# A change to a kernel

A Trainium2 kernel in raw Bass. Each change is traced through the code before it is run; then its result is given, and at the end why.

## The inputs

From the reference program:

~~~python
D_MODEL = 1024
BATCH = 1
SEQ = 512
DEPTH = 2
CHUNK = 64
Q_BLOCK = 128
MEM_LEN = 256
MLA_HEADS = 8
QK_NOPE_DIM = 64
QK_ROPE_DIM = 32
V_HEAD_DIM = 64
Q_LORA_RANK = 256
KV_LORA_RANK = 256
MLA_WIDTH = MLA_HEADS * V_HEAD_DIM
CONV_WIDTH = D_MODEL - MLA_WIDTH
CONV_TAPS = 31
IN_COLS = Q_LORA_RANK + KV_LORA_RANK + QK_ROPE_DIM + 2 * CONV_WIDTH
XA_HEADS = 4
XA_HEAD_DIM = D_MODEL // XA_HEADS
FFN_HIDDEN = ((8 * D_MODEL + 3 * 256 - 1) // (3 * 256)) * 256
ALPHA = (2.0 * DEPTH) ** 0.25
BETA = (8.0 * DEPTH) ** -0.25
ROPE_BASE = 10000.0
LN_EPS = 1e-5
RMS_EPS = 1e-6
DEPTH_2 = 1
HEAD_DIM = 64
ATTN_PAIRS = ((128, 1), (512, 4), (2048, 16))
ATTN_GROUPS = 3
ATTN_HEADS_PER_GROUP = 8
ATTN_BLOCK = 64
ROPE_THETA = 10000.0
RET_HEADS = 8
RET_QK_DIM = 64
RET_V_DIM = 128
RET_CHUNK = 128
MOE_GROUPS = 8
MOE_EXPERTS_PER_GROUP = 8
MOE_N_EXPERTS = MOE_GROUPS * MOE_EXPERTS_PER_GROUP
MOE_TOP_K = 2
MOE_HIDDEN = 512
MOE_BLOCK = 128
NORM_EPS = 1e-6
def setup_inputs(seed=0):
    out = dict(first_inputs(seed))
    for name, value in second_inputs(seed + 1).items():
        if name != "x":
            out[name + "_2"] = value
    return out
def setup_inputs(seed=0):
    import zlib
    import numpy as np
    out = dict(_drawn_inputs(seed))
    spreads = {}
    factors = {'mix_b_in': 4.368,
     'mla_q_norm': 8.0,
     'mla_kv_norm': 8.0,
     'conv_dw_b': 3.391,
     'conv_norm_g': 4.239,
     'conv_norm_b': 5.552,
     'norm_mix_w_2': 2.918,
     'b_branch_gate_2': 8.0,
     'ret_gn_w_2': 5.31,
     'norm_moe_w_2': 2.952,
     'moe_b_group_2': 6.906,
     'moe_b_expert_2': 7.187,
     'norm_final_w_2': 2.786}
    for name, (base, spread) in spreads.items():
        noise = np.random.default_rng([zlib.crc32(name.encode()), seed]).standard_normal(out[name].shape)
        drawn = base * np.exp(spread * noise) if base else spread * noise
        out[name] = jnp.asarray(drawn.astype(out[name].dtype))
    for name, factor in factors.items():
        out[name] = (out[name] * factor).astype(out[name].dtype)
    return out
~~~

## The kernel

This version passes the check below. Parts that the changes do not touch are left out, as marked.

~~~python
from contextlib import ExitStack, nullcontext
import numpy as np
import concourse.bass as bass
from concourse import mybir
F32 = mybir.dt.float32
F32R = mybir.dt.float32r
I32 = mybir.dt.int32
BF16 = mybir.dt.bfloat16
F16 = mybir.dt.float16
ALU = mybir.AluOpType
ACT = mybir.ActivationFunctionType
AX = mybir.AxisListType
P = 128
S = 512
NT = S // P
D = 1024
KD = D // P
DEPTH = 2
BANK = 512
MEM = 256
MT = MEM // P
HEADS, NOPE, ROPE, VDIM = 8, 64, 32, 64
# ... lines 23 to 29 left out
XHD = D // XH
# ... lines 31 to 36 left out
AH, AHD, NG = 8, 64, 3
# ... lines 38 to 40 left out
GROUPS, PER_GROUP = 8, 8
EXPERTS = GROUPS * PER_GROUP
EH = 512
CAP = 64
MORE = (2 * S - CAP) // CAP
BLOCKS = EXPERTS + MORE
NEG = -1.0e30
FAR = 1024.0
VCOLS = NG * P
PC_LAYER = 1 + 2 * CT + 4 + CT * TAPS + 3 * CT
PC_KR, PC_UA, PC_UG, PC_QN, PC_W = 0, 1, 1 + CT, 1 + 2 * CT, 5 + 2 * CT
# ... lines 52 to 58 stand in the diff
STAGES = ("setup", "mixer0", "cross0", "ffn0", "mixer1", "cross1", "ffn1", "attention", "retention", "merge",
          "router", "experts", "more", "combine")
LANES = ("tensor", "scalar", "vector", "gpsimd")
class Nothing:
    def then_inc(self, semaphore, by):
        return self
class Lane:
    def __init__(self, net, name, engine):
        self.net, self.name, self.engine = net, name, engine
        self.seen, self.count, self.stage, self.latest, self.cursor = {}, 0, None, (None, 0), 0
    def begin(self, stage):
        self.stage, self.count = stage, 0
    def wait_ge(self, semaphore, value):
        if value and self.seen.get(semaphore, 0) < value:
            self.seen[semaphore] = value
            if self.engine is not None:
                self.engine.wait_ge(self.net.handles[semaphore], value)
    def tick(self, *mark):
        semaphore = f"{self.stage}_{self.name}_done"
        self.count += 1
        self.latest = (semaphore, self.count)
        self.net.note(mark, self.latest)
        return self.net.handles.get(semaphore), 1
# ... lines 82 to 87 left out
    def own(self):
        return self.latest
    def matmul(self, *a, **k):
        return self.engine.matmul(*a, **k) if self.engine is not None else Nothing()
# ... lines 92 to 99 left out
    def tensor_tensor(self, *a, **k):
        return self.engine.tensor_tensor(*a, **k) if self.engine is not None else Nothing()
    def scalar_tensor_tensor(self, *a, **k):
        return self.engine.scalar_tensor_tensor(*a, **k) if self.engine is not None else Nothing()
# ... lines 104 to 128 left out
    def take(self, e, *product):
        n, mark = self.free.pop(0)
        if mark is not None:
            e.wait_ge(*self.net.at(*mark))
        self.net.bank_of[product] = n
        return self.net.psum[n]
    def give(self, product, *mark):
        self.free.append((self.net.bank_of[product], mark))
class Net:
# ... lines 138 to 150 left out
    def at(self, *mark):
        return self.marks.get(mark, (None, 0)) if self.counting else self.marks[mark]
    def bank(self, *product):
        return self.psum[self.bank_of[product]] if product in self.bank_of or not self.counting else self.psum[0]
# ... lines 155 to 166 left out
        at = (self.nc.sbuf_base + 31) // 32 * 32
# ... lines 168 to 171 left out
    def rounded(self, x):
        return bass.AP(self.twins[x.tensor.name], x.offset, x.ap)
# ... lines 174 to 178 left out
        at = self.work_at + 4 * self.taken
# ... lines 180 to 192 left out
    def memory(self):
# ... lines 194 to 196 left out
        self.x_tok = self.sb("x_tok", [P, NT, D])
# ... lines 198 to 202 left out
        self.cols = self.sb("cols", [P, PC_ALL])
        self.gain, self.shift = self.norm_room[:, 0:D], self.norm_room[:, D:2 * D]
        self.stat = self.sb("stat", [P, NT, 2, 6])
        self.mean_var = self.sb("mean_var", [P, NT, 2])
        self.root = self.sb("root", [P, NT, 8])
# ... lines 208 to 215 left out
        self.xT = self.sb_twin("xT", [P, KD, S])
# ... lines 217 to 337 left out
        W = GROUPS + EXPERTS
        carve_from(ret_at)
        self.hn_low, self.hn_high = carve("hn_low", NT, D, twin=True), carve("hn_high", NT, D, twin=True)
# ... lines 341 to 343 left out
        self.tri, self.ones = carve("tri", P), carve("ones", P)
        self.router_w = carve("router_w", KD, W)
        self.router_b = carve("router_b", W)
        self.down8, self.iota64 = carve("down8", 8), carve("iota64", EXPERTS)
        self.logits = carve("logits", NT, W)
# ... lines 349 to 352 left out
        self.both, self.rank, self.wide = (carve(n, NT, EXPERTS) for n in ("both", "rank", "wide"))
        self.local, self.from_far = carve("local", NT, EXPERTS), carve("from_far", EXPERTS)
# ... lines 355 to 361 left out
        self.chosen = [carve(f"chosen{j}", NT, 2, CAP, twin=True) for j in range(2)]
# ... lines 363 to 457 left out
    def add_slot(self, name, slot, *marks):
        self.slots.append((name, slot, marks))
# ... lines 460 to 472 left out
    def split_high(self, e, n):
        before = self.split_rank[n] - 3
# ... lines 475 to 477 left out
        e.activation(self.rounded(self.piece_high(n)), self.piece_flat(n), ACT.Copy).then_inc(*e.tick("high", n))
    def split_low(self, e, n):
# ... lines 480 to 482 left out
        e.tensor_tensor(self.rounded(flat), flat, self.rounded(self.piece_high(n)).bitcast(F32),
                        ALU.subtract).then_inc(*e.tick("split", n))
# ... lines 485 to 516 left out
    def product(self, e, out, lhs, rhs, kt, first=True, last=True):
        for k in range(kt):
# ... lines 519 to 524 left out
            for n, (x, y) in enumerate(terms):
                ins = e.matmul(out, x, y, start=(first and k == 0 and n == 0),
                               stop=(last and k == kt - 1 and n == len(terms) - 1))
        return ins
    def transposes(self, e, bank, blocks, width=P, lo=0):
        for j, block in enumerate(blocks):
            ins = e.transpose(bank[:, j * width:(j + 1) * width], block, self.ident[lo:lo + width, lo:lo + width])
        return ins
# ... lines 533 to 535 left out
        at = slice(half * S // 2, (half + 1) * S // 2)
        return lambda k: (self.xT[:, k, at], self.xT_low[:, k, at])
    def two_by_halves_pe(self, e, n, banks, key, marks):
        for half in range(2):
            for c in range(2):
# ... lines 541 to 544 left out
                ins = self.product(e, banks[c][:, half * S // 2:(half + 1) * S // 2], self.piece_cols(n, c * P, P),
                                   self.x_half(half), KD)
                ins.then_inc(*(e.tick(*marks[c]) if half else e.tick()))
# ... lines 548 to 575 left out
    def load_norm(self, e, key, g, b, *before):
        if before:
            e.wait_ge(*self.at(*before))
        gain, shift = self.norm_params(key)
        e.dma_start(gain[:, :], g.partition_broadcast(P)).then_inc(*e.lands("norm_param_loads", key, "gain"))
        if b is not None:
            e.dma_start(shift[:, :], b.partition_broadcast(P)).then_inc(*e.lands("norm_param_loads", key, "shift"))
    def root_dve(self, e, i, n, var, scale, eps, *mark):
        e.tensor_scalar(self.root[:, i, 0:n], var, scale, eps, ALU.mult, ALU.add).then_inc(*e.tick("arg", *mark))
    def root_pool(self, e, i, n, *mark):
# ... lines 586 to 588 left out
        e.tensor_tensor(r, r, self.power[:, 0:n], ALU.pow).then_inc(*e.tick("root", *mark))
    def out_tile_pe(self, e, key, kt, lhs, lhs_ready, half, k0, n, i):
        rows = self.piece_rows(n)
        last = k0 + rows == kt
        bank = self.psum[self.bank_of[key, half, i]] if k0 else self.banks.take(e, key, half, i)
# ... lines 594 to 596 left out
        self.product(e, bank[:, :], lambda k: lhs(k0 + k, i), self.piece_cols(n, 0, BANK), rows,
                     first=(k0 == 0), last=last).then_inc(*e.tick(key, "sum", half, i, k0))
# ... lines 599 to 634 left out
    def project_out_dve(self, e, key, label, kt, scale, normed, x_from, after=None, begun=0, late=0):
        pieces = 2 * len(range(0, kt, SLOT // BANK))
        first = max(pieces // 2, 3 if normed else 0)
# ... lines 638 to 649 left out
    def norm_dve(self, e, key, i):
        x = self.x_tok[:, i, :]
        gain, shift = self.norm_params(key)
# ... lines 653 to 740 left out
        bank = self.banks.take(e, "q_turn", layer, g)
# ... lines 742 to 749 left out
        bank = self.banks.take(e, "q_swap", layer, g)
# ... lines 751 to 754 left out
    def pair_pe(self, e, layer, h):
        bank = self.banks.take(e, "q", layer, h // 2)
        cols = slice(h * NOPE, (h + 2) * NOPE)
        self.product(e, bank[:, :], lambda k: self.up_q[:, k, cols], lambda k: self.cT[:, k, :], 2).then_inc(
            *e.tick("pe", "q", layer, h // 2))
        bank = self.banks.take(e, "k", layer, h // 2)
# ... lines 761 to 803 left out
    def mixer_pe(self, e, layer):
        e.begin(f"mixer{layer}")
        l, banks, at = layer, self.banks, self.at
# ... lines 807 to 844 left out
        bank = banks.take(e, "kr_swap", l)
# ... lines 846 to 864 left out
        for i in range(NT):
# ... lines 866 to 869 left out
            for k in range(2):
                ins = e.matmul(bank[:, :], self.cT[:, 2 + k, i * P:(i + 1) * P], self.up_kv[:, k, HEADS * NOPE:], start=(k == 0), stop=(k == 1))
# ... lines 872 to 874 left out
        for n in range(len(steps) + 3):
# ... lines 876 to 912 left out
            if 3 <= n:
# ... lines 914 to 917 left out
                bank, row = self.bank("y", l, h // 2), (h % 2) * VDIM
                e.wait_ge(*at("pT", l, n - 3))
                e.wait_ge(*at("v_tok", l, NT - 1))
                for j in range(i + 1):
                    ins = e.matmul(bank[row:row + VDIM, i * P:(i + 1) * P],
# ... lines 923 to 927 left out
        bank = self.banks.take(e, "zT", layer, i)
# ... lines 929 to 933 left out
    def half_keys_pe(self, e, layer, u):
# ... lines 935 to 943 left out
        cols = self.piece_cols(n, c % 2 * P, P)
# ... lines 945 to 950 left out
    def half_values_pe(self, e, layer, u):
# ... lines 952 to 960 left out
        cols = self.piece_cols(n, 0, 2 * P)
        self.product(e, self.bank("mem_v", layer, q, m)[:, 0:2 * P],
                     lambda k: self.memT[:, k0 + k, m * P:(m + 1) * P], lambda k: cols(k0 + k), KD // 2,
                     first=(k0 == 0), last=(k0 > 0)).then_inc(*e.tick("pe", "mem_v", layer, q, m, k0))
# ... lines 965 to 990 left out
        l, at = layer, self.at
# ... lines 992 to 1077 left out
        l, at = layer, self.at
# ... lines 1079 to 1158 left out
        bank = self.bank("zT", layer, i)
# ... lines 1160 to 1197 left out
    def cross_pe(self, e, layer):
        e.begin(f"cross{layer}")
        l, banks, at = layer, self.banks, self.at
# ... lines 1201 to 1212 left out
        for j in range(KD // 2):
            n = self.pe_piece(e, "cross query")
            both = (2 * j, 2 * j + 1)
# ... lines 1216 to 1233 left out
        for n in range(len(steps) + 3):
            if n < len(steps):
# ... lines 1236 to 1241 left out
                for k in range(2):
                    ins = e.matmul(bank[:, 0:MEM], self.qT[:, 2 * h + k, i * P:(i + 1) * P], self.mem_kT[:, 2 * h + k, :],
# ... lines 1244 to 1254 left out
            if 3 <= n and (n - 3) % NT == NT - 1:
                h = (n - 3) // NT
                for v in range(2):
# ... lines 1258 to 1260 left out
                    for m in range(MT):
                        ins = e.matmul(bank[:, :], self.mem_v[:, m, h * XHD + v * P:h * XHD + (v + 1) * P],
# ... lines 1263 to 1275 left out
        l, at, a = layer, self.at, self.a
# ... lines 1277 to 1322 left out
        l, at = layer, self.at
# ... lines 1324 to 1382 left out
    def ffn_pe(self, e, layer):
        e.begin(f"ffn{layer}")
        l, banks = layer, self.banks
        for part, f0, f1 in (("a", 0, FH), ("b", FH, FT)):
            for f in range(f0, f1, 2):
                both = range(f, min(f + 2, f1))
# ... lines 1389 to 1416 left out
        banks = [self.banks.take(e, "a_qk", 0, n) for n in range(2)]
# ... lines 1418 to 1456 left out
    def ffn_act(self, e, layer):
        e.begin(f"ffn{layer}")
        l, at, a = layer, self.at, self.a
        for part, f0, f1 in (("a", 0, FH), ("b", FH, FT)):
            for f in range(f0, f1, 2):
                both = range(f, min(f + 2, f1))
# ... lines 1463 to 1487 left out
    def ffn_dve(self, e, layer):
        e.begin(f"ffn{layer}")
        l, at = layer, self.at
        for part, f0, f1 in (("a", 0, FH), ("b", FH, FT)):
            for f in range(f0, f1, 2):
                both = range(f, min(f + 2, f1))
# ... lines 1494 to 1533 left out
    def square_act(self, e, i, out_row, key, *ready):
        for mark in ready:
            e.wait_ge(*self.at(*mark))
        e.activation(out_row, self.x_tok[:, i, :], ACT.Square, accum_out=self.small[:, 40 + i:41 + i]).then_inc(
            *e.tick(key, "squared", i))
    def rms_dve(self, e, i, out_row, gain, key, loaded, apart=1):
        self.rms_arg_dve(e, i, key)
        self.rms_row_dve(e, i, out_row, gain, key, loaded, apart)
    def rms_arg_dve(self, e, i, key):
        e.wait_ge(*self.at(key, "squared", i))
        self.root_dve(e, i, 1, self.small[:, 40 + i:41 + i], 1.0 / D, RMS_EPS, key, i)
    def rms_row_dve(self, e, i, out_row, gain, key, loaded, apart=1):
        e.wait_ge(*self.at("root", key, i))
        e.wait_ge(*self.at(*loaded))
        x = self.x_tok[:, i, :]
        if apart > 1:
            out_row = out_row.rearrange("p (t a) -> p t a", t=apart)
            x, gain = (v.rearrange("p (a t) -> p t a", t=apart) for v in (x, gain))
        e.scalar_tensor_tensor(out=out_row, in0=x, scalar=self.root[:, i, 0:1], in1=gain,
                               op0=ALU.mult, op1=ALU.mult).then_inc(*e.tick(key, "rms", i))
# ... lines 1554 to 1560 left out
        bank = self.bank("a_qk", pair, n)
# ... lines 1562 to 1577 left out
    def item_pe(self, e, pair, item):
# ... lines 1579 to 1594 left out
        bank, x = self.banks.take(e, "a_v", pair, n), self.x_tile(n)
        for part, piece in enumerate(self.held):
            rows = self.piece_rows(piece)
            e.wait_ge(*self.piece_ready(piece))
            ins = self.product(e, bank[:, 0:VCOLS], lambda k: x(part * rows + k), self.piece_cols(piece, 0, VCOLS), rows,
                               first=(part == 0), last=(part == 1))
            if part == 0 and n == NT - 1:
                ins.then_inc(*e.tick())
                self.release(e, piece)
        ins.then_inc(*e.tick("pe", "a_v", pair, n))
# ... lines 1605 to 1648 left out
    def attention_pe(self, e):
# ... lines 1650 to 1653 left out
        for n in range(len(steps) + 1):
            first, second, others = self.items_beside(n)
# ... lines 1656 to 1676 left out
    def scores_pe(self, e, n, pair, r):
# ... lines 1678 to 1684 left out
        for g in (1, 2):
            for hh, lo in enumerate(heads):
                ins = e.matmul(far[hh][:, (g - 1) * P:g * P], q[lo, g, mine], k_[lo, g, mine], start=True, stop=True)
        ins.then_inc(*e.tick("pe", "a_s", n))
# ... lines 1689 to 1698 left out
        bank = self.banks.take(e, "apT", n, 2)
# ... lines 1700 to 1702 left out
    def results_pe(self, e, n, pair, r):
        v = self.vs[pair % 2]
        bank = self.banks.take(e, "ay", pair) if r == 0 else self.bank("ay", pair)
# ... lines 1706 to 1709 left out
        for j, (g, tile) in enumerate(tiles):
            for hh in range(2):
                lo = hh * AHD
                ins = e.matmul(bank[lo:lo + AHD, r * P:(r + 1) * P], v[:, tile, g * P + lo:g * P + lo + AHD],
                               self.aprobsT[hh][:, j, :], start=(j == 0), stop=(j == 5))
        ins.then_inc(*e.tick("pe", "ay", n))
# ... lines 1716 to 1719 left out
    def attention_act(self, e):
        e.begin("attention")
        a, at = self.a, self.at
# ... lines 1723 to 1729 left out
        for n in range(len(steps) + 1):
            first, second, others = self.items_beside(n)
# ... lines 1732 to 1758 left out
        at = 4 * ((2 * n + hh) % 4)
# ... lines 1760 to 1772 left out
    def attention_dve(self, e):
# ... lines 1774 to 1777 left out
        for n in range(len(steps)):
            first, second, others = self.items_beside(n)
# ... lines 1780 to 1818 left out
    def tokens_by_pe(self, e, label, done):
        for half in range(2):
            for i in range(NT):
                self.banks.take(e, label, half, i)
            for k0 in (0, KD // 2):
                n = self.pe_piece(e, label)
                for i in range(NT):
                    e.wait_ge(*self.piece_ready(n))
                    self.product(e, self.bank(label, half, i)[:, :], lambda k: self.x_tile(i)(k0 + k),
                                 self.piece_cols(n, 0, BANK), KD // 2, first=(k0 == 0), last=(k0 > 0)).then_inc(
# ... lines 1829 to 1834 left out
        bank = self.banks.take(e, "rs", h, j)
# ... lines 1836 to 1841 left out
    def retention_pe(self, e):
        e.begin("retention")
        banks, at = self.banks, self.at
# ... lines 1845 to 1859 left out
        for h in range(RH):
# ... lines 1861 to 1866 left out
            for i in range(NT):
# ... lines 1868 to 1871 left out
                for j in range(NT):
                    ins = e.matmul(bank[:, i * P:(i + 1) * P], self.weigh[(4 * h + j) % 7][:, i * P:(i + 1) * P],
                                   self.v_r[h // 4][:, j, h % 4 * RV:(h % 4 + 1) * RV], start=(j == 0), stop=(j == NT - 1))
                ins.then_inc(*e.tick("pe", "ro", h, i))
# ... lines 1876 to 1880 left out
    def retention_act(self, e):
        e.begin("retention")
        a, at = self.a, self.at
# ... lines 1884 to 1924 left out
        for h in range(RH):
            for i in self.first_turns(h):
                self.rows_to_T_act(e, "y_retT", i, self.y_retT, parts=(0,))
            e.wait_ge(*at("root", "r", h))
            for i in range(NT):
                dst = self.y_ret[:, i, h * RV:(h + 1) * RV]
                e.wait_ge(*at("r_centered", h, i))
                e.activation(dst, dst, ACT.Copy, scale=self.root[:, h % 4, i:i + 1]).then_inc(*e.tick("r_out", h, i))
# ... lines 1933 to 1947 left out
        own = self.table(h)[:, (NT - 1) * P:NT * P]
# ... lines 1949 to 1951 left out
        at = (NT - 1 - j) * P
# ... lines 1953 to 1958 left out
    def retention_dve(self, e):
        e.begin("retention")
        at = self.at
# ... lines 1962 to 1968 left out
        e.tensor_scalar(e_, u_, 1.0, None, ALU.is_equal).then_inc(*e.tick())
# ... lines 1970 to 1981 left out
        e.scalar_tensor_tensor(out=self.lg, in0=d_, scalar=0.0, in1=l_, op0=ALU.min, op1=ALU.subtract).then_inc(
            *e.tick("lg"))
        for half in range(2):
            self.dve_piece(e, "retention gate")
            self.dve_piece(e, "retention gate")
            for i in range(NT):
                dst = self.y_ret[:, i, half * BANK:(half + 1) * BANK]
                e.wait_ge(*at("r_gate", half, i))
                e.wait_ge(*at("ret_norm", "gain"))
                e.tensor_tensor(dst, dst, self.gain[:, half * BANK:(half + 1) * BANK], ALU.mult).then_inc(
# ... lines 1992 to 2023 left out
        for h in range(RH):
# ... lines 2025 to 2037 left out
            rt = self.root[:, h % 4, 0:NT]
# ... lines 2039 to 2042 left out
            for i in range(NT):
                dst = self.y_ret[:, i, h * RV:(h + 1) * RV]
                e.scalar_tensor_tensor(out=dst, in0=bank[:, i * P:(i + 1) * P], scalar=self.mean_var[:, i, 0:1], in1=dst,
                                       op0=ALU.subtract, op1=ALU.mult).then_inc(*e.tick("r_centered", h, i))
# ... lines 2047 to 2050 left out
    def retention_pool(self, e):
        e.begin("retention")
        parts = MORE * CAP // 8
# ... lines 2054 to 2057 left out
        e.dma_start(self.y_slots[EXPERTS * CAP:, :].rearrange("(p r) d -> p r d", r=8),
                    self.shift[0:parts, :].unsqueeze(1).broadcast_to([parts, 8, D])).then_inc(
# ... lines 2060 to 2067 left out
        for h in range(RH):
            rt = self.root[:, h % 4, 0:NT]
            e.wait_ge(*self.at("arg", "r", h))
            e.wait_ge(*e.own())
            e.tensor_tensor(rt, rt, self.power[:, 0:NT], ALU.pow).then_inc(*e.tick("root", "r", h))
# ... lines 2073 to 2076 left out
    def merge_pe(self, e):
        e.begin("merge")
        banks, at = self.banks, self.at
        y_of = {"attention": (lambda k: (self.y_attT[:, k, :], self.y_attT_low[k]), NT, [("ay_split", pair) for pair in range(4)]),
                "retention": (lambda k: (self.y_retT[:, k, :], self.y_retT_low[:, k, :]), KD, self.x_marks("y_retT"))}
        for c0, branch in self.merge_groups():
# ... lines 2083 to 2095 left out
            for c in (c0, c0 + 1):
                bank = banks.take(e, "m_branch", branch, c)
                e.wait_ge(*self.piece_ready(n))
                for mark in ready:
                    e.wait_ge(*at(*mark))
                self.product(e, bank[:, :], self.piece_cols(n, (c - c0) * P, P), y_, kt).then_inc(
                    *e.tick("pe", "m_branch", branch, c))
# ... lines 2103 to 2112 stand in the diff
    def merge_act(self, e):
        e.begin("merge")
        at = self.at
        for c0, branch in self.merge_groups():
            self.act_piece(e, f"{branch}'s gate")
            for c in (c0, c0 + 1):
                at_ = PC_GATE + (KD if branch == "retention" else 0) + c
# ... lines 2120 to 2123 left out
                e.activation(self.merge_gate(c, branch), self.bank("m_gate", branch, c)[:, :], ACT.Sigmoid,
                             bias=self.cols[:, at_:at_ + 1]).then_inc(*e.tick("m_gate", branch, c))
# ... lines 2126 to 2133 left out
        self.load_norm(e, "moe_norm", self.a["norm_moe_w_2"][0], None, "r_gained", 1, NT - 1)
        self.project_out_act(e, "mixer out", KD)
    def merge_dve(self, e):
        e.begin("merge")
        at = self.at
        for c0, branch in self.merge_groups():
# ... lines 2140 to 2150 left out
            if branch == "retention":
                for c in (c0, c0 + 1):
                    low = self.mT_low[:, c, :]
                    b0, b1 = (self.merge_gate(c, b).rearrange("p (r a) -> p r a", r=DIL) for b in ("attention", "retention"))
                    e.wait_ge(*e.own())
                    e.tensor_tensor(low.rearrange("p (a r) -> p r a", r=DIL), b0, b1, ALU.add).then_inc(
                        *e.tick("m_sum", c))
# ... lines 2158 to 2186 stand in the diff
            ins = e.matmul(bank[:, n * EXPERTS:NT * EXPERTS], self.ones, both[:, 0:(NT - n) * EXPERTS], start=False,
# ... lines 2188 to 2204 stand in the diff
        e.begin("router")
# ... lines 2206 to 2227 stand in the diff
        for b in (0, 4):
            e.wait_ge(*self.at("pe", "hnT", i, b))
            e.activation(self.xT[:, b:b + 4, i * P:(i + 1) * P],
                         self.bank("hnT", i, b)[:, :].rearrange("p (j c) -> p j c", j=4), ACT.Copy).then_inc(
                *e.tick("hnT", i, b))
    def router_pool(self, e):
        e.begin("router")
        e.wait_ge(*self.at("m_sum", KD - 1))
        e.wait_ge(*e.own())
        e.memset(self.ones, 1.0).then_inc(*e.tick("ones"))
        for i in range(NT):
            self.root_pool(e, i, 1, "moe_norm", i)
    def first_best(self, e, out, scores, best):
        down = self.down8.unsqueeze(1).broadcast_to([P, NT, 8])
# ... lines 2242 to 2245 left out
        e.tensor_tensor(self.t8, scores, best.unsqueeze(2).broadcast_to([P, NT, 8]), ALU.is_equal).then_inc(*e.tick())
# ... lines 2247 to 2251 left out
        e.tensor_tensor(out, down, top.unsqueeze(2).broadcast_to([P, NT, 8]), ALU.is_equal).then_inc(*e.tick())
    def row(self, x, n):
        return x.unsqueeze(1).broadcast_to([P, NT, n])
    def router_dve(self, e):
        e.begin("router")
        at = self.at
        W = GROUPS + EXPERTS
        logits, oh_g, ohs, wide = self.logits, self.oh_g, self.ohs, self.wide
# ... lines 2260 to 2270 stand in the diff
                        logits[:, :, GROUPS:].rearrange("p i (g e) -> p i e g", g=GROUPS),
                        oh_g.unsqueeze(2).broadcast_to([P, NT, PER_GROUP, GROUPS]), ALU.mult).then_inc(*e.tick())
        s8 = self.s8
        e.wait_ge(*e.own())
        e.tensor_reduce(s8.rearrange("p i e -> p (i e)"), wide.rearrange("p i (e g) -> p (i e) g", e=PER_GROUP), AX.X,
# ... lines 2276 to 2279 left out
        self.first_best(e, ohs[1], s8, m2)
        e.wait_ge(*e.own())
        e.tensor_tensor(self.t8, ohs[0], ohs[1], ALU.add).then_inc(*e.tick())
        e.wait_ge(*e.own())
# ... lines 2284 to 2293 stand in the diff
        gmax, m1, m2, d_ = self.v4[0], self.v4[3], self.v4[4], self.v4[5]
        e.tensor_tensor(self.g8, self.logits[:, :, 0:GROUPS], gmax.unsqueeze(2).broadcast_to([P, NT, 8]),
                        ALU.subtract).then_inc(*e.tick("g8"))
        e.tensor_tensor(d_, m2, m1, ALU.subtract).then_inc(*e.tick("apart"))
        e.tensor_copy(rank.rearrange("p i e -> p (i e)"), self.bank("rank")[:, 0:NT * EXPERTS]).then_inc(
            *e.tick("rank_copied"))
        count = self.bank("count")[:, 0:EXPERTS]
        e.wait_ge(*at("pe", "count"))
        e.tensor_scalar(extra, count, float(CAP), None, ALU.is_gt).then_inc(*e.tick())
        for m in range(2, S // CAP):
            e.wait_ge(*e.own())
            e.scalar_tensor_tensor(out=extra, in0=count, scalar=float(m * CAP), in1=extra, op0=ALU.is_gt,
                                   op1=ALU.add).then_inc(*(e.tick("counted") if m == S // CAP - 1 else e.tick()))
        e.wait_ge(*e.own())
        e.wait_ge(*at("ones"))
        e.tensor_tensor_scan(ends, self.ones[:, 0:EXPERTS], extra, 0.0, ALU.mult, ALU.add).then_inc(*e.tick())
        e.wait_ge(*e.own())
        e.tensor_tensor(self.begins, ends, extra, ALU.subtract).then_inc(*e.tick())
        e.wait_ge(*e.own())
        e.tensor_tensor(self.e15, ends.unsqueeze(1).broadcast_to([P, MORE, EXPERTS]),
                        self.iota64[:, 0:MORE].unsqueeze(2).broadcast_to([P, MORE, EXPERTS]), ALU.is_le).then_inc(*e.tick())
# ... lines 2315 to 2323 left out
        at = self.at
# ... lines 2325 to 2337 left out
    def slots_dve(self, e, n):
# ... lines 2339 to 2341 left out
        e.tensor_tensor(pick.rearrange("p i (g e) -> p i g e", g=GROUPS),
                        self.oh_g.unsqueeze(3).broadcast_to([P, NT, GROUPS, PER_GROUP]),
                        self.ohs[n].unsqueeze(2).broadcast_to([P, NT, GROUPS, PER_GROUP]), ALU.mult).then_inc(*e.tick())
        for out, by in ((rk, self.rank), (ex, self.row(self.iota64, EXPERTS)), (bg, self.row(self.begins, EXPERTS))):
# ... lines 2346 to 2350 left out
        e.tensor_scalar(fl, rk, float(CAP), None, ALU.is_ge).then_inc(*e.tick())
        e.wait_ge(*e.own())
        e.scalar_tensor_tensor(out=bg, in0=bg, scalar=float(EXPERTS - 1), in1=ex, op0=ALU.add,
                               op1=ALU.subtract).then_inc(*e.tick())
# ... lines 2355 to 2359 left out
        e.scalar_tensor_tensor(out=self.slot_f[n], in0=bg, scalar=float(CAP), in1=rk, op0=ALU.mult,
# ... lines 2361 to 2363 left out
    def gather_pe(self, e, q):
        ch = self.chosen[q % 2]
        for half in range(2):
            bank = self.banks.take(e, "rows", q, half)
# ... lines 2368 to 2374 stand in the diff
                                   start=(i == 0 and part == 0), stop=(i == NT - 1 and part == 1))
            ins.then_inc(*e.tick("pe", "rows", q, half))
            self.banks.give(("rows", q, half), "rows", q, half)
    def rows_T_pe(self, e, q):
# ... lines 2379 to 2384 left out
    def hidden_pe(self, e, n, wg, wu):
        bank, x = self.banks.take(e, "hidden", n), self.xeT[n // 2 % 2]
        for half in range(2):
            e.wait_ge(*self.at("xeT", n // 2, half))
        for k in range(KD):
            for part, w in ((0, wg), (1, wu)):
                ins = e.matmul(bank[part * CAP:(part + 1) * CAP, :], x[:, k, n % 2, :], w(k),
                               start=(k == 0), stop=(k == KD - 1))
        ins.then_inc(*e.tick("pe", "hidden", n))
        self.banks.give(("hidden", n), "hidden", n)
    def hidden_T_pe(self, e, n):
        bank = self.banks.take(e, "ehidT", n)
        e.wait_ge(*self.at("hidden", n))
        self.transposes(e, bank, [self.hids[n % 2][:, j * P:(j + 1) * P] for j in range(EH // P)], CAP, CAP).then_inc(
            *e.tick("pe", "ehidT", n))
        self.banks.give(("ehidT", n), "ehidT", n)
    def out_pe(self, e, n, wd):
        bank, hT = self.banks.take(e, "out", n), self.ehidT[n % 2]
        e.wait_ge(*self.at("ehidT", n))
        for k in range(EH // P):
            for half in range(2):
                ins = e.matmul(bank[half * CAP:(half + 1) * CAP, :], hT[:, k, :],
                               wd[:, k, half * BANK:(half + 1) * BANK], start=(k == 0), stop=(k == EH // P - 1))
        ins.then_inc(*e.tick("pe", "out", n))
# ... lines 2409 to 2415 left out
    def experts_pe(self, e):
# ... lines 2417 to 2420 left out
        p01, p2h0, h12, memory = self.pair_slots
        self.add_slot("att", self.att_single, ("pe", "m_branch", "retention", KD - 1))
        self.add_slot("outs", self.outs_single, ("pe", "m_branch", "retention", KD - 1))
        self.add_slot("mT", self.mT_pair, ("merge_out", "summed", 1, NT - 1))
# ... lines 2425 to 2435 stand in the diff
        self.lower_pe(e, 0)
        self.gather_pe(e, 1)
        self.rows_T_pe(e, 1)
        self.hidden_T_pe(e, 1)
# ... lines 2440 to 2466 left out
    def silu_act(self, e, n):
# ... lines 2468 to 2470 left out
        e.activation(self.silus[n % 2], self.bank("hidden", n)[0:CAP, :], ACT.Silu).then_inc(*e.tick("e_silu", n))
    def hidden_T_act(self, e, n):
        e.wait_ge(*self.at("pe", "ehidT", n))
        e.activation(self.ehidT[n % 2].rearrange("p a b -> p (a b)"), self.bank("ehidT", n)[:, 0:4 * CAP],
                     ACT.Copy).then_inc(*e.tick("ehidT", n))
    def out_act(self, e, n, semaphore):
# ... lines 2477 to 2483 left out
        for half in range(2):
            e.dma_start(self.y_slots[n * CAP:(n + 1) * CAP, half * BANK:(half + 1) * BANK],
                        o[half * CAP:(half + 1) * CAP, :]).then_inc(*e.lands(f"{semaphore}{n % 3}", "stored", n, half))
# ... lines 2487 to 2516 left out
    def hidden_dve(self, e, n):
# ... lines 2518 to 2521 left out
        silu, up = (v.rearrange("p (a t) -> p t a", t=EH // P)
                    for v in (self.silus[n % 2], self.bank("hidden", n)[CAP:2 * CAP, :]))
        e.tensor_tensor(out, silu, up, ALU.mult).then_inc(
            *e.tick("hidden", n))
# ... lines 2526 to 2540 stand in the diff
                self.rows_T_dve(e, n // 2)
            if n == 0:
                self.counts_dve(e)
            if n in (3, 4):
# ... lines 2545 to 2576 left out
    def more_chosen_dve(self, e, first):
        q = first // 2
        e.wait_ge(*self.at("pe", "rows", q - 2, 1))
        for n in (first, first + 1):
            base = float(n * CAP)
            for i in range(NT):
                ch, tmp = self.chosen[q % 2][:, i, n - first, :], self.wide[:, i, 0:CAP]
                e.wait_ge(*e.own())
                e.tensor_scalar(self.rounded(ch), self.iota64, base, self.slot_f[0][:, i:i + 1], ALU.add,
                                ALU.is_equal).then_inc(*e.tick())
                e.wait_ge(*e.own())
                e.tensor_scalar(tmp, self.iota64, base, self.slot_f[1][:, i:i + 1], ALU.add, ALU.is_equal).then_inc(*e.tick())
                e.wait_ge(*e.own())
                e.tensor_tensor(self.rounded(ch), self.rounded(ch).bitcast(F32), tmp, ALU.add).then_inc(
                    *(e.tick("chosen", q) if (n, i) == (first + 1, NT - 1) else e.tick()))
# ... lines 2592 to 2608 left out
        before, latest = dict(e.seen), e.latest
# ... lines 2610 to 2618 left out
    def combine_act(self, e):
        e.begin("combine")
        e.wait_ge(*self.at("pe", "rows", EXPERTS // 2 - 1, 1))
        e.dma_start(self.last_gain, self.a["norm_final_w_2"].partition_broadcast(P)).then_inc(
            *e.lands("last_norm_load", "last_norm", "gain"))
# ... lines 2624 to 2653 left out
        self.banks = Banks(self)
# ... lines 2655 to 2705 left out
    def sync(self, e):
        last_up = max(n for n, (label, _, _) in enumerate(self.plan) if label == "ffn up")
        for i, n in ((0, 0), (1, None), (2, 1), (3, None)):
            e.dma_start(self.x_tok[:, i, :], self.a["x"][0, i * P:(i + 1) * P, :]).then_inc(
# ... lines 2710 to 2720 left out
        for i in range(NT):
            e.wait_ge(*self.at("last_norm", "rms", i))
            e.dma_start(self.result[0, i * P:(i + 1) * P, :], self.results[i]).then_inc(*e.lands("stores", "written", i))
    def count(self):
# ... lines 2725 to 2731 left out
def both_blocks(nc, a, result):
    with ExitStack() as ctx:
        net = Net(nc, ctx, a, result)
        net.count()
# ... lines 2736 to 2792 left out
def columns(inputs):
    out = np.zeros((P, PC_ALL), np.float32)
    tile = lambda v: np.asarray(v).reshape(-1, P).T
    for l in range(DEPTH):
        o = l * PC_LAYER
        b = np.asarray(inputs["mix_b_in"])[l]
# ... lines 2799 to 2802 left out
        out[:, o + PC_QN:o + PC_QN + 2] = tile(np.asarray(inputs["mla_q_norm"])[l])
        out[:, o + PC_QN + 2:o + PC_QN + 4] = tile(np.asarray(inputs["mla_kv_norm"])[l])
        w = np.asarray(inputs["conv_dw_w"])[l].reshape(TAPS, CT, P)
        out[:, o + PC_W:o + PC_W + CT * TAPS] = w.transpose(2, 1, 0).reshape(P, CT * TAPS)
        out[:, o + PC_DWB:o + PC_DWB + CT] = tile(np.asarray(inputs["conv_dw_b"])[l])
# ... lines 2808 to 2813 stand in the diff
           "ln3_g", "ln3_b", "norm_mix_w_2", "w_in_2", "ret_gn_w_2", "w_attn_branch_2", "w_ret_branch_2",
           "w_out_2", "norm_moe_w_2", "moe_w1_2", "moe_w3_2", "moe_w2_2", "norm_final_w_2"]
def arranged(inputs):
    arrays = {n: np.ascontiguousarray(inputs[n]) for n in _DIRECT}
    arrays["cols"] = columns(inputs)
    w = np.asarray(inputs["w_in_2"])[0][:, :3 * NG * AH * AHD].reshape(D, 3, NG, AH // 2, P)
# ... lines 2820 to 2824 left out
    arrays["decays"] = np.concatenate([inputs["ret_decay_fwd_2"], inputs["ret_decay_bwd_2"]])
    arrays["router_w"] = np.concatenate([inputs["moe_w_group_2"][0], inputs["moe_w_expert_2"][0]], axis=1)
    arrays["router_b"] = np.concatenate([inputs["moe_b_group_2"][0], inputs["moe_b_expert_2"][0]])
    arrays.update(constants())
    return arrays
def kernel(**inputs):
# ... lines 2831 to 2833 left out
    arrays = {f"in_{n}": v for n, v in arranged(inputs).items()}
# ... lines 2835 to 2840 left out
~~~

## The check

Each version is built for the chip and then run in the instruction-level simulator with its race detector on. The run must end, and the outputs must be finite and agree with the reference within bounds. A version can fail by a data race, a semaphore race, a deadlock, NaN or inf, wrong values, a read of memory that it has not written, or a refusal by the build. The simulator fills memory that was never written with NaN and refuses most reads of bytes that still belong to an earlier tile.

## Change 1, to the kernel above

~~~diff
--- before.py
+++ after.py
@@ -52,7 +52,8 @@
 PC_DWB = PC_W + CT * TAPS
 PC_CNG, PC_CNB = PC_DWB + CT, PC_DWB + 2 * CT
 PC_GATE = DEPTH * PC_LAYER
-PC_ALL = PC_GATE + 2 * KD
+PC_NORM = PC_GATE + 2 * KD
+PC_ALL = PC_NORM + KD
 SLOT = KD * BANK // 2
 WORK = 107 * 256
 XT_LOW_AT = 84 * 256
@@ -2103,10 +2104,14 @@
                 banks.give(("m_branch", branch, c), "m_half", branch, c)
             self.release(e, n)
         def turned(i):
-            if i:
+            if i == 0:
+                for j in (0, 1):
+                    self.rows_to_T_pe_f32(e, j)
                 return
+            self.banks.take(e, "router")
             for j in (0, 1):
-                self.rows_to_T_pe_f32(e, j)
+                self.logits_pe(e, j)
+            self.rows_to_T_pe_f32(e, 2)
         self.project_out_pe(e, "merge_out", "mixer out", KD,
                             lambda k, i: (self.mT[:, k, i * P:(i + 1) * P], self.mT_low[:, k, i * P:(i + 1) * P]),
                             lambda k: ("m_split", k), turned)
@@ -2158,29 +2163,32 @@
                     e.wait_ge(*at("m_high", c))
                     self.low_of(e, low, low, self.mT[:, c, :]).then_inc(*e.tick("m_split", c))
         def normed(i):
-            self.rms_dve(e, i, self.hn_low[:, i, :], self.gain[:, :], "moe_norm", ("moe_norm", "gain"), KD)
+            if i == 0:
+                e.wait_ge(*at("router_tables", "iota"))
+                e.tensor_tensor(self.router_w, self.router_w,
+                                self.cols[:, PC_NORM:PC_NORM + KD].unsqueeze(2).broadcast_to([P, KD, GROUPS + EXPERTS]),
+                                ALU.mult).then_inc(*e.tick("router_w"))
+            if i < NT - 1:
+                self.rms_dve(e, i, self.hn_low[:, i, :], self.gain[:, :], "moe_norm", ("moe_norm", "gain"), KD)
             if i == 2:
                 self.hn_split_dve(e, 0)
         self.project_out_dve(e, "merge_out", "mixer out", KD, 1.0, False, lambda i: ("ffn1b", "normed", i), normed)
     def router_pe(self, e):
         e.begin("router")
         banks, at = self.banks, self.at
-        W = GROUPS + EXPERTS
-        bank = banks.take(e, "router")
-        e.wait_ge(*at("router_tables", "iota"))
-        for i in range(NT):
-            if i % 2 == 0:
-                self.rows_to_T_pe_f32(e, 2 + i // 2)
-            for b in (0, 4):
-                e.wait_ge(*at("hnT", i, b))
-            for k in range(KD):
-                ins = e.matmul(bank[:, i * W:(i + 1) * W], self.xT[:, k, i * P:(i + 1) * P], self.router_w[:, k, :],
-                               start=(k == 0), stop=(k == KD - 1))
-            ins.then_inc(*(e.tick("pe", "router") if i == NT - 1 else e.tick()))
-        banks.give(("router",), "logits")
-        bank = banks.take(e, "rank")
+        self.rows_to_T_pe_f32(e, NT - 1)
+        self.logits_pe(e, 2)
+        self.logits_pe(e, NT - 1)
+        banks.give(("router",), "logits", NT - 1)
+        bank = banks.take(e, "first_rank")
         e.wait_ge(*at("both"))
         e.wait_ge(*at("ones"))
+        e.matmul(bank[:, 0:2 * NT], self.tri, self.both[:, :, 0:2], start=True, stop=False).then_inc(*e.tick())
+        for n in range(1, NT):
+            ins = e.matmul(bank[:, 2 * n:2 * NT], self.ones, self.both[:, 0:NT - n, 0:2], start=False, stop=(n == NT - 1))
+        ins.then_inc(*e.tick("pe", "first_rank"))
+        banks.give(("first_rank",), "first_local")
+        bank = banks.take(e, "rank")
         both = self.both.rearrange("p i e -> p (i e)")
         e.matmul(bank[:, 0:NT * EXPERTS], self.tri, both, start=True, stop=False).then_inc(*e.tick())
         for n in range(1, NT):
@@ -2188,17 +2196,28 @@
                            stop=(n == NT - 1))
         ins.then_inc(*e.tick("pe", "rank"))
         banks.give(("rank",), "rank_copied")
-        bank = banks.take(e, "count")
+    def count_pe(self, e):
+        bank = self.banks.take(e, "count")
         for j in range(NT):
             ins = e.matmul(bank[:, 0:EXPERTS], self.ones, self.both[:, j, :], start=(j == 0),
                            stop=(j == NT - 1))
         ins.then_inc(*e.tick("pe", "count"))
-        banks.give(("count",), "counted")
+        self.banks.give(("count",), "counted")
+    def logits_pe(self, e, i):
+        W = GROUPS + EXPERTS
+        bank = self.bank("router")
+        e.wait_ge(*self.at("router_w"))
+        for b in (0, 4):
+            e.wait_ge(*self.at("hnT", i, b))
+        for k in range(KD):
+            ins = e.matmul(bank[:, i * W:(i + 1) * W], self.xT[:, k, i * P:(i + 1) * P], self.router_w[:, k, :],
+                           start=(k == 0), stop=(k == KD - 1))
+        ins.then_inc(*e.tick("pe", "router", i))
     def rows_to_T_pe_f32(self, e, i):
         for b in (0, 4):
             bank = self.banks.take(e, "hnT", i, b)
-            e.wait_ge(*self.at("moe_norm", "rms", i))
-            self.transposes(e, bank, [self.hn_low[:, i, (b + j) * P:(b + j + 1) * P] for j in range(4)]).then_inc(
+            e.wait_ge(*self.at("merge_out", "added", 1, i))
+            self.transposes(e, bank, [self.x_tok[:, i, (b + j) * P:(b + j + 1) * P] for j in range(4)]).then_inc(
                 *e.tick("pe", "hnT", i, b))
             self.banks.give(("hnT", i, b), "hnT", i, b)
     def router_act(self, e):
@@ -2206,22 +2225,28 @@
         a, at = self.a, self.at
         e.wait_ge(*at("m_sum", KD - 1))
         for name, dst, src in (("tri", self.tri, a["c_tri"]),
-                               ("w", self.router_w, a["router_w"].rearrange("(p t) n -> p t n", p=P)),
+                               ("w", self.router_w, a["router_w"].rearrange("(t p) n -> p t n", p=P)),
                                ("b", self.router_b, a["router_b"].partition_broadcast(P)),
                                ("down", self.down8, a["c_down8"].partition_broadcast(P)),
                                ("iota", self.iota64, a["c_iota64"].partition_broadcast(P))):
             e.dma_start(dst, src).then_inc(*e.lands("side_loads", "router_tables", name))
-        for i in range(NT):
-            self.square_act(e, i, self.hn_high[:, i, :], "moe_norm", ("merge_out", "added", 1, i))
-            if i:
-                self.hn_turned_act(e, i - 1)
-                self.hn_high_act(e, i - 1)
+        square = lambda i: self.square_act(e, i, self.hn_high[:, i, :], "moe_norm", ("merge_out", "added", 1, i))
+        square(0)
+        square(1)
+        self.hn_high_act(e, 0)
+        square(2)
+        self.hn_turned_act(e, 0)
+        self.hn_turned_act(e, 1)
+        self.hn_high_act(e, 1)
+        self.hn_turned_act(e, 2)
+        self.hn_high_act(e, 2)
         self.hn_turned_act(e, NT - 1)
+        square(NT - 1)
         self.hn_high_act(e, NT - 1)
     def hn_high_act(self, e, i):
+        e.wait_ge(*self.at("moe_norm", "rms", i))
         self.high_of(e, self.hn_high[:, i, :], self.hn_low[:, i, :]).then_inc(*e.tick("hn_high", i))
     def hn_split_dve(self, e, i):
-        e.wait_ge(*self.at("pe", "hnT", i, 4))
         e.wait_ge(*self.at("hn_high", i))
         self.low_of(e, self.hn_low[:, i, :], self.hn_low[:, i, :], self.hn_high[:, i, :]).then_inc(*e.tick("hn_split", i))
     def hn_turned_act(self, e, i):
@@ -2260,11 +2285,16 @@
         gmax, m1, m2 = self.v4[0], self.v4[3], self.v4[4]
         e.wait_ge(*at("router_tables", "iota"))
         e.tensor_scalar(self.from_far, self.iota64, -1.0, FAR, ALU.mult, ALU.add).then_inc(*e.tick())
-        for i in range(1, NT):
+        for i in range(1, NT - 1):
             self.hn_split_dve(e, i)
-        e.wait_ge(*at("pe", "router"))
-        e.tensor_tensor(logits, self.bank("router")[:, 0:NT * W].rearrange("p (i w) -> p i w", i=NT),
-                        self.row(self.router_b, W), ALU.add).then_inc(*e.tick("logits"))
+        for i in range(NT):
+            if i == NT - 1:
+                self.rms_arg_dve(e, i, "moe_norm")
+            e.wait_ge(*at("pe", "router", i))
+            e.wait_ge(*at("root", "moe_norm", i))
+            e.scalar_tensor_tensor(out=logits[:, i, :], in0=self.bank("router")[:, i * W:(i + 1) * W],
+                                   scalar=self.root[:, i, 0:1], in1=self.router_b, op0=ALU.mult,
+                                   op1=ALU.add).then_inc(*e.tick("logits", i))
         self.first_best(e, oh_g, logits[:, :, 0:GROUPS], gmax)
         e.wait_ge(*e.own())
         e.tensor_tensor(wide.rearrange("p i (e g) -> p i e g", e=PER_GROUP),
@@ -2284,10 +2314,25 @@
         e.tensor_tensor(self.both.rearrange("p i (g e) -> p i g e", g=GROUPS),
                         oh_g.unsqueeze(3).broadcast_to([P, NT, GROUPS, PER_GROUP]),
                         self.t8.unsqueeze(2).broadcast_to([P, NT, GROUPS, PER_GROUP]), ALU.mult).then_inc(*e.tick("both"))
+        self.rms_row_dve(e, NT - 1, self.hn_low[:, NT - 1, :], self.gain[:, :], "moe_norm", ("moe_norm", "gain"), KD)
+        first = self.local[:, :, 0:2]
+        e.wait_ge(*at("pe", "first_rank"))
+        e.scalar_tensor_tensor(out=first, in0=self.both[:, :, 0:2], scalar=FAR,
+                               in1=self.bank("first_rank")[:, 0:2 * NT].rearrange("p (i e) -> p i e", i=NT),
+                               op0=ALU.mult, op1=ALU.subtract).then_inc(*e.tick("first_local"))
+        e.wait_ge(*e.own())
+        self.chosen_dve(e, 0)
+        self.hn_split_dve(e, NT - 1)
         e.wait_ge(*at("pe", "rank"))
         e.scalar_tensor_tensor(out=self.local.rearrange("p i e -> p (i e)"), in0=self.both.rearrange("p i e -> p (i e)"),
                                scalar=FAR, in1=self.bank("rank")[:, 0:NT * EXPERTS], op0=ALU.mult,
                                op1=ALU.subtract).then_inc(*e.tick("local"))
+    def chosen_dve(self, e, n):
+        for i in range(NT):
+            e.tensor_tensor(self.rounded(self.chosen[n // 2 % 2][:, i, :, :]),
+                            self.from_far.unsqueeze(1).broadcast_to([P, 2, CAP]),
+                            self.local[:, i, n:n + 2].unsqueeze(2).broadcast_to([P, 2, CAP]),
+                            ALU.is_equal).then_inc(*(e.tick("chosen", n // 2) if i == NT - 1 else e.tick()))
     def counts_dve(self, e):
         at = self.at
         rank, ends, extra = self.rank, self.ends, self.extra
@@ -2368,7 +2413,6 @@
             e.wait_ge(*self.at("chosen", q))
             for i in range(NT):
                 e.wait_ge(*self.at("hn_split", i))
-            for i in range(NT):
                 for part, hn in enumerate((self.hn_high, self.hn_low)):
                     ins = e.matmul(bank[:, :], self.rounded(ch[:, i, :, :].rearrange("p a c -> p (a c)")),
                                    self.rounded(hn[:, i, half * BANK:(half + 1) * BANK]),
@@ -2425,11 +2469,12 @@
         self.add_slot("01", p01, piece[0], piece[1])
         self.add_slot("20", p2h0, piece[2], high[0])
         self.add_slot("12", h12, high[1], high[2])
+        self.add_slot("xT", self.xT[:, :, :].rearrange("p k s -> p (k s)"), ("pe", "router", NT - 1))
         self.add_slot("norms", memory, ("moe_norm", "rms", NT - 1), ("pe", "m_branch", "retention", KD - 1))
-        self.add_slot("xT", self.xT[:, :, :].rearrange("p k s -> p (k s)"), ("pe", "router"))
         assert len(self.slots) == self.dense + 8
         self.gather_pe(e, 0)
         self.rows_T_pe(e, 0)
+        self.count_pe(e)
         self.upper_pe(e, 0)
         self.upper_pe(e, 1)
         self.hidden_T_pe(e, 0)
@@ -2526,15 +2571,11 @@
     def experts_dve(self, e):
         e.begin("experts")
         for n in range(EXPERTS + 1):
-            if n < EXPERTS and n % 2 == 0:
+            if 0 < n < EXPERTS and n % 2 == 0:
                 e.wait_ge(*self.at("local"))
                 if n >= 4:
                     e.wait_ge(*self.at("pe", "rows", n // 2 - 2, 1))
-                for i in range(NT):
-                    e.tensor_tensor(self.rounded(self.chosen[n // 2 % 2][:, i, :, :]),
-                                    self.from_far.unsqueeze(1).broadcast_to([P, 2, CAP]),
-                                    self.local[:, i, n:n + 2].unsqueeze(2).broadcast_to([P, 2, CAP]),
-                                    ALU.is_equal).then_inc(*(e.tick("chosen", n // 2) if i == NT - 1 else e.tick()))
+                self.chosen_dve(e, n)
             if n >= 1:
                 self.hidden_dve(e, n - 1)
             if n < EXPERTS and n % 2 == 0:
@@ -2808,6 +2849,7 @@
         out[:, o + PC_CNG:o + PC_CNG + CT] = tile(np.asarray(inputs["conv_norm_g"])[l])
         out[:, o + PC_CNB:o + PC_CNB + CT] = tile(np.asarray(inputs["conv_norm_b"])[l])
     out[:, PC_GATE:PC_GATE + 2 * KD] = tile(np.asarray(inputs["b_branch_gate_2"])[0])
+    out[:, PC_NORM:PC_NORM + KD] = tile(np.asarray(inputs["norm_moe_w_2"])[0])
     return out
 _DIRECT = ["x", "mem", "positions", "mix_w_in", "mix_b_in", "mla_w_uq", "mla_w_ukv", "mix_w_o",
            "ln1_g", "ln1_b", "xa_w_q", "xa_w_kv", "xa_w_o", "ln2_g", "ln2_b", "ffn_w_in", "ffn_w_down",
~~~

### Trace

1. Hunks in order.
 - Constants: `PC_NORM`, with `PC_ALL` 8 columns wider (32 bytes per partition of `cols`).
 - `turned`: call 0 transposes tiles 0 and 1; a later call takes bank `router`, runs logits 0 and 1, and transposes tile 2.
 - `normed`: scales `router_w` in place, and skips tile 3's rms.
 - `router_pe`: tile 3, logits 2 and 3, new bank `first_rank`, then `rank`. `count` moves to `count_pe`.
 - `rows_to_T_pe_f32`: reads `x_tok` instead of `hn_low`.
 - `router_act`: weights laid out "(t p)", new order of squares, turns and highs.
 - `hn_split_dve`: one wait removed.
 - `router_dve`: logits per tile, late rms row 3, early `chosen` 0 from `local[:, :, 0:2]`.
 - `gather_pe`, slot order, `experts_dve`, `columns`: follow the above.

2. Are the values still the same? The old norm wrote with `apart=KD`, so block t, column a held feature 8a+t, matching "(p t)". The new blocks of `x_tok` are contiguous: block t, row p is feature 128t+p, and "(t p) n -> p t n" puts that row there. `tile(v)` is `reshape(-1, P).T`, so column t, row p holds gain 128t+p, and the product uses `[P, KD]` broadcast over 72. The root is per token, so it factors out: `logits = bank * root + router_b`. The algebra agrees.

3. Who writes `router_w` before it is scaled, and who holds PE back? DVE waits on `("router_tables", "iota")`, the fifth of the five `router_tables` loads on `side_loads`; the full count means all five landed. PE waits on `at("router_w")`. PE's own `iota` wait is gone, though it reads `tri` in `first_rank`. It waits on `router_w` and `both`, both ticked by DVE after its `iota` wait, so the order is carried over. The new `cols` columns are filled in `columns` and belong to the one array.

4. Do the transposes read finished data? `e.wait_ge(*self.at("merge_out", "added", 1, i))` is the mark `square_act` also uses on the same row. The removed `("pe", "hnT", i, 4)` wait protected `hn_low` from being overwritten under PE's read; PE's transposes no longer read it. `hn_split_dve` still waits on `hn_high`, whose ACT instruction now waits on `("moe_norm", "rms", i)`. That closes the read of `hn_low`, and since rms waits on `squared`, it also orders the scratch write of `hn_high` by the square.

5. Is there a cycle across queues? ACT runs square 0, square 1, high 0, square 2, turned 0, turned 1, high 1, turned 2, high 2, turned 3, square 3, high 3.
 - DVE's `normed(2)` needs squared 2 and `hn_high` 0; both come from the first four ACT entries, needing only added 0 to 2 and rms 0.
 - PE's later `turned` call needs `hnT` 0 and 1 (turned 0, 1) and `router_w`, issued in `normed(0)`.
 - DVE in the router splits 1 and 2, needing high 1 and 2. High 2 follows turned 2, which needs PE's transpose of tile 2 in `turned`.
 - For i=3, `rms_arg_dve` needs square 3, after turned 3, which needs `router_pe`'s first line and added 3.
 - High 3 waits on the rms row that DVE issues after `both`; nothing before `both` needs high 3.
 No cycle appears. Which indices `project_out_pe` passes to `turned` stands in omitted lines. The old call 0 needed tile 1 already issued, so the calls lag the tiles; a second call more than once would take `router` twice, and no printed line shows that.

6. Are there enough banks? `router` stays held while two `hnT` banks per tile cycle, released by ACT's copies. `first_rank` is given back on `first_local`, `rank` on `rank_copied`, `count` on `counted`. PE takes `first_rank`, `rank`, the rows and transpose banks, then `count`; DVE reaches `counts_dve` after `rows_T_dve(0)`, in the same order as PE's `rows_T_pe(0)`, `count_pe`. No wait points back.

7. Is `first_rank` right? `tri` times `both[:, :, 0:2]` fills columns 0 to 7. For n=1 `ones` adds tiles 0 to 2 to columns 2 to 7; n=2 adds to 4 to 7; n=3 to 6 to 7 and stops. That is the two-column copy of `rank`. `first` is FAR·both minus this, and an own wait precedes `chosen_dve(0)`. Later the full `local` rewrites the same values; both are on DVE, the earlier write is already waited for, and the earlier readers precede it in a queue the Trainium skill calls strict FIFO.

8. Does the gather get all its operands? It waits on `chosen` 0, then `hn_split` i just before each tile's matmuls. Split 3 is issued after `chosen_dve(0)` and after high 3. For n=2 on, `experts_dve` still waits on `local`, and from n=4 on the rows that last used that `chosen` buffer. The `xT` slot waits on `("pe", "router", NT - 1)`, the last PE read of `xT`; `norms` waits on rms 3, the late read of the gain.

9. Logits are now read per tile. All four tiles share one bank: columns 0:72, 72:144, 144:216, 216:288. DVE waits on `("pe", "router", 0)` and reads 0:72; PE may then be writing 216:288 for tile 3. Columns are disjoint, so no bytes race. By bank, does anything order them? DVE arrives after split 2, hence after high 2, and PE's tile 3 matmuls start after turned 3, the next ACT work. Nothing separates DVE's reads of tiles 0 to 2 from them. The Trainium skill's PSUM page says a TensorE write beside a VectorE read of one bank and quadrant raises a collision even at disjoint columns. The question stays open: the passing retention code likewise ticks `("pe", "ro", h, i)` per 128-column slice of one bank, though the lines that wait on those marks are left out.

10. Does a later tile's `start=True` spoil an earlier one? It clears bits, not data, and each tile's group is finished before the next starts, so sums survive.

11. Weighing. Layout, dependencies, banks and slots close. The riskiest new access is DVE's per-tile read of bank `router` beside PE's write of tile 3; its bytes are guarded by the per-tile mark, its bank is not. If overlap by bank is reported, a data race comes first; this is possible, not certain on every schedule. The forecast leans to a pass.

Verdict before the run: it passes the check (chance of passing: 66 in 100).

### Result

The version failed with a data race.

~~~text
PsumBankConflict: PSUM bank conflict (core 0): PE WRITE(bank6) and the earlier DVE READ(bank6) both use PSUM bank 6, partitions 0-31, and nothing orders them: the earlier instruction is DVE instruction #1948 and engine PE is only synchronized with DVE instructions through #1943.
Prior Instruction I-20942 : DVE TensorScalarPtr out=[dt.float32@logits_194_set+72:[[288, 128], [1, 72]]] in=[dt.float32@bank6_set+72:[[512, 128], [1, 72]], dt.float32@root_set+8:[[32, 128], [1, 1]], dt.float32@router_b_191_set:[[72, 128], [1, 72]]] op0=AluOpType.mult reverse0=False op1=AluOpType.add reverse1=False apply_transpose=False is_tensor_scalar_addr=False is_scalar_tensor_tensor=True is_tensor_tensor_scan=False negate_second_output=False  update:S[router_vector_done]++1
Current Instruction I-10597 :  PE Matmult wait:S[router_scalar_done]>=11 out=[dt.float32@bank6_set+144:[[512, 128], [1, 72]]] in=[dt.float32@router_w_190_set:[[576, 128], [1, 72]], dt.float32@xT_set+256:[[4096, 128], [1, 128]]] start_tensor_calc=True stop_tensor_calc=False tile_size=(128, 128) tile_position=(0, 0) 
~~~

## Trying a fix

Step 9 found this unguarded pair. In bank 6, DVE #1948 reads tile 1 (`bank6_set+72`) and PE writes tile 2 (`bank6_set+144`), synchronized only through #1943. Every DVE logits read must follow `("pe", "router", NT - 1)`; `router` has no later PE write before its release.

~~~diff
--- before.py
+++ after.py
@@ -2291,5 +2291,5 @@
             if i == NT - 1:
                 self.rms_arg_dve(e, i, "moe_norm")
-            e.wait_ge(*at("pe", "router", i))
+            e.wait_ge(*at("pe", "router", NT - 1))
             e.wait_ge(*at("root", "moe_norm", i))
             e.scalar_tensor_tensor(out=logits[:, i, :], in0=self.bank("router")[:, i * W:(i + 1) * W],
~~~

All logits writes now precede all DVE reads of their bank, and the bank is released only on `("logits", NT - 1)`. The longer wait adds no cycle: splits 1 and 2 are already issued, and PE's last group needs tile 3 turned, not a later DVE result. `first_rank`, `rank` and `count` are read after their last matmul. Later early-chosen or numerical faults may still be hidden, but the printed dependencies favour a pass. Chance of passing: 84 in 100.

The patched version failed with a data race.

~~~text
RaceCondition: Single-core race (core 0)
WRITE(local_218) without proper synchronization with prior op READ(local_218) which is DVE instruction #1974, but this WRITE is only synchronized with DVE instructions through #1973.
Prior Instruction I-20993 : DVE TensorTensor wait:S[router_vector_done]>=30 out=[dt.float32r@chosen0_rounded_233_set:[[512, 128], [1, 128]]] in=[dt.float32@from_far_219_set:[[64, 128], [0, 2], [1, 64]], dt.float32@local_218_set:[[256, 128], [1, 2], [0, 64]]] op=AluOpType.is_equal  update:S[router_vector_done]++1
[cut]
~~~

### A second try, on top of the first

The bank conflict is gone; the first cause was right, and a fault it hid now shows. The message's READ is DVE #1974, the tile 0 instruction of `chosen_dve(e, 0)`, reading two columns of `local_218`. The later WRITE of `local` is synchronized only through #1973; the rest is cut. Before `chosen_dve`, `e.wait_ge(*e.own())` covers the `first_local` write, not the four later reads. Neither `hn_split_dve(e, NT - 1)` nor the `rank` wait adds the missing wait. The change's early choice set this off, and step 7 wrongly let queue order suffice. An own wait before the full write covers every read. The new `0 < n` likewise drops the `local` wait ahead of `counts_dve`, whose `rank_copied` frees the bank `local` reads. That wait is restored too.

~~~diff
--- before.py
+++ after.py
@@ -2324,4 +2324,5 @@
         self.chosen_dve(e, 0)
         self.hn_split_dve(e, NT - 1)
+        e.wait_ge(*e.own())
         e.wait_ge(*at("pe", "rank"))
         e.scalar_tensor_tensor(out=self.local.rearrange("p i e -> p (i e)"), in0=self.both.rearrange("p i e -> p (i e)"),
@@ -2582,4 +2583,5 @@
                 self.rows_T_dve(e, n // 2)
             if n == 0:
+                e.wait_ge(*self.at("local"))
                 self.counts_dve(e)
             if n in (3, 4):
~~~

The own wait targets split 3, already issued, so all four reads of `local` are complete before its rewrite. The `rank` bank's release follows both of its readers, with the second wait as without it. Neither waits on later work, so no cycle is added, and no count or space changes. A remaining risk is an unexercised hazard in the reordered expert slots or a numerical difference from the folded norm, but the printed dependencies agree. Chance of passing: 82 in 100.

The patched version passed the check.

The run confirms the last patch as a whole under the check (not on a chip); neither wait was tested alone. The first patch orders the two accesses of the bank conflict, and the own wait orders the rewrite of `local` after its early reads. The wait before `counts_dve` answers no message: no run reported a fault there, and `rows_T_dve`, whose lines are left out, may already hold such a wait, so its need is not shown. Through the first patch DVE's logits reads no longer overlap PE's later tiles, and the `local` rewrite also waits for split 3. The first cause's "must follow `("pe", "router", NT - 1)`" is too strong: a PE wait on the earlier `logits` marks would also order the accesses, and another bank would leave nothing to order. The first try also says that step 9 found the reported pair. Step 9 named PE's tile 3, while the message names PE's tile 2 beside DVE's read of tile 1.

## Why change 1 failed

Before the change DVE waited for `("pe", "router")`, ticked only by the last tile, so every PE write preceded every read. The Trainium skill's PSUM page gives the deciding rule: a TensorE write beside a VectorE read in one bank and quadrant collides even at disjoint columns, and the read mostly returns wrong data. A run on the chip could raise `PSUM_COLLISION` and read wrong logits whenever the two accesses overlap in time.

The second fault falls under another rule: a DVE write over bytes that an earlier DVE instruction reads needs a wait or an explicit drain that covers that read, and the check does not take DVE's queue order for it. Before the change `local` was written in full before any `chosen` instruction read it, so no such rewrite existed. The rewrite puts the same values in columns 0:2, as step 7 says, so this second fault alone would not have changed a result; the own wait gives the check the order that it asks for.

The trace in hindsight. Step 9 held the rule and the open question, then lost both. It wrote that "Nothing separates DVE's reads of tiles 0 to 2 from them" and cited the skill's statement about disjoint columns. It nevertheless left the question open by pointing at `("pe", "ro", h, i)` in the retention code, which is no evidence about this bank. Step 11 called the race merely possible and forecast a pass, although a race detector needs only the absence of an order.

Step 9 also looked at one pair only, PE's tile 3 against reads of tiles 0 to 2. `self.logits_pe(e, 2)` waits for `router_w` and the two `hnT` marks of tile 2, and step 5's own ACT order shows high 2 directly after turned 2. That places DVE's first reads beside PE's tile 2, with no wait on a `logits` mark before it. The claim of step 11 that banks close is false for the same reason, and its claim that dependencies close is false under this check for the rewrite of `local` as well.

Step 7 asked the right question about `local` and checked the earlier write, but accepted the strict FIFO queue for the earlier readers. The second run shows that the check asks for a wait there.

To carry over. When a change splits one wait on a finished PSUM bank into waits per column slice, check that each read and each TensorE write of that bank and quadrant are ordered one way or the other, because disjoint columns do not order them. When it adds an early read of a buffer that is later rewritten, check the rewrite for a wait on that read, even on the same engine.
